# A change to a kernel

A Trainium2 kernel in raw Bass. Each change is traced through the code before it is run; then its result is given, and at the end why.

## The inputs

From the reference program:

~~~python
D_MODEL = 1024
BATCH = 1
SEQ = 512
DEPTH = 1
CHUNK = 64
MIX_WIDTH = D_MODEL
A_HEADS = 8
A_KV_HEADS = 2
A_HEAD_DIM = 64
A_WIDTH = A_HEADS * A_HEAD_DIM
WINDOW = 128
WINDOW_CHUNKS = max(1, round(WINDOW / CHUNK))
B_HEADS = 4
B_KEY_DIM = 128
B_VAL_DIM = 128
B_WIDTH = B_HEADS * B_VAL_DIM
ROPE_BASE = 10000.0
GN_EPS = 1e-5
REL_BUCKETS = 32
REL_MAX_DIST = 128
N_GROUPS = 4
EXPERTS_PER_GROUP = 4
N_EXPERTS = N_GROUPS * EXPERTS_PER_GROUP
TOP_K_IN_GROUP = 2
D_EXPERT = 512
RMS_EPS = 1e-6
IN_SPLITS = [A_WIDTH, A_KV_HEADS * A_HEAD_DIM, A_KV_HEADS * A_HEAD_DIM,
             B_HEADS * B_KEY_DIM, B_HEADS * B_KEY_DIM, B_WIDTH, B_WIDTH]
IN_COLS = sum(IN_SPLITS)
kernel_name = "hymba_swa_sink_retention_hier_moe"
_drawn_inputs = setup_inputs
def setup_inputs(seed: int = 0) -> dict:
    key = jax.random.key(seed)
    ks = jax.random.split(key, 17)
    f = jnp.float32
    nrm = lambda k, shape, s: jax.random.normal(k, shape, f) * s
    return {
        "x": nrm(ks[0], (BATCH, SEQ, D_MODEL), 1.0),
        "norm1_g": 1.0 + nrm(ks[1], (DEPTH, D_MODEL), 0.01),
        "w_in": nrm(ks[2], (DEPTH, D_MODEL, IN_COLS), D_MODEL ** -0.5),
        "attn_sinks": nrm(ks[3], (DEPTH, A_HEADS), 0.5),
        "rel_bias": nrm(ks[4], (REL_BUCKETS, A_HEADS), 0.5),
        "ret_gn_g": 1.0 + nrm(ks[5], (DEPTH, B_WIDTH), 0.01),
        "w_out": nrm(ks[6], (DEPTH, MIX_WIDTH, D_MODEL), MIX_WIDTH ** -0.5),
        "norm2_g": 1.0 + nrm(ks[7], (DEPTH, D_MODEL), 0.01),
        "router_group_w": nrm(ks[8], (DEPTH, D_MODEL, N_GROUPS), D_MODEL ** -0.5),
        "router_group_b": nrm(ks[9], (DEPTH, N_GROUPS), 0.01),
        "router_expert_w": nrm(ks[10], (DEPTH, D_MODEL, N_EXPERTS), D_MODEL ** -0.5),
        "router_expert_b": nrm(ks[11], (DEPTH, N_EXPERTS), 0.01),
        "w_gate": nrm(ks[12], (DEPTH, N_EXPERTS, D_MODEL, D_EXPERT), D_MODEL ** -0.5),
        "w_up": nrm(ks[13], (DEPTH, N_EXPERTS, D_MODEL, D_EXPERT), D_MODEL ** -0.5),
        "w_down": nrm(ks[14], (DEPTH, N_EXPERTS, D_EXPERT, D_MODEL), D_EXPERT ** -0.5),
        "final_norm_g": 1.0 + nrm(ks[15], (D_MODEL,), 0.01),
    }
def setup_inputs(seed=0):
    import zlib
    import numpy as np
    out = dict(_drawn_inputs(seed))
    spreads = {}
    factors = {'norm1_g': 3.044,
     'attn_sinks': 64.0,
     'ret_gn_g': 5.344,
     'norm2_g': 4.455,
     'router_group_b': 36.768,
     'router_expert_b': 16.765,
     'final_norm_g': 32.846}
    for name, (base, spread) in spreads.items():
        noise = np.random.default_rng([zlib.crc32(name.encode()), seed]).standard_normal(out[name].shape)
        drawn = base * np.exp(spread * noise) if base else spread * noise
        out[name] = __import__('jax').numpy.asarray(drawn.astype(out[name].dtype))
    for name, factor in factors.items():
        out[name] = (out[name] * factor).astype(out[name].dtype)
    return out
~~~

## The kernel

This version passes the check below. Parts that the changes do not touch are left out, as marked.

~~~python
from contextlib import ExitStack
import math
import numpy as np
import concourse.bass as bass
from concourse import mybir
P = 128
ALU = mybir.AluOpType
ACT = mybir.ActivationFunctionType
F32 = mybir.dt.float32
F32R = mybir.dt.float32r
I32 = mybir.dt.int32
BF16 = mybir.dt.bfloat16
AX_X = mybir.AxisListType.X
D = 1024
S = 512
T = S // P
# ... lines 17 to 20 left out
N_GROUPS, PER_GROUP = 4, 4
E = N_GROUPS * PER_GROUP
F = 512
KF = F // P
N_LOGITS = N_GROUPS + E
# ... lines 26 to 79 left out
def build(nc, x, norm1_g, w_in, attn_sinks, rel_bias, ret_gn_g, w_out, norm2_g, rg_w, rg_b, re_w, re_b,
          w_gate, w_up, w_down, final_g, table, out):
    ctx = ExitStack()
    with ctx:
# ... lines 84 to 103 left out
        rbias, _ = sb("rbias", N_LOGITS)
        rw, _ = sb("rw", KD * N_LOGITS)
# ... lines 106 to 116 left out
        ps = ctx.enter_context(nc.psum_tensor("ps", [P, 8, 512], F32))
# ... lines 118 to 149 left out
        gain_cols = over[:, T * N_LOGITS:T * N_LOGITS + 2 * KD].bitcast(F32)
# ... lines 151 to 162 left out
        lg = over[:, 0:T * N_LOGITS].bitcast(F32).rearrange("p (t g j) -> p t g j", t=T, j=PER_GROUP)
# ... lines 164 to 175 left out
        sum_sq, rms, eps = stat[:, 0:12], stat[:, 12:24], stat[:, 44:46]
# ... lines 177 to 217 left out
        h2_ready, h2_out, x2_turned, x2_copied, lg_ready, half_done = (
            sem(n) for n in ("h2_ready", "h2_out0", "x2_turned", "x2_copied", "lg_ready", "half_done"))
# ... lines 220 to 290 left out
        def _(sp):
# ... lines 292 to 335 left out
            for n in range(RING2):
# ... lines 337 to 341 left out
                elif n == O_P // GRAN:
                    sp.wait_ge(lg_ready, 2 * T)
# ... lines 344 to 381 left out
        def _(pool):
# ... lines 383 to 407 left out
            pool.dma_start(rbias[:, 0:N_GROUPS], bass.AP(rg_b.tensor, 0, [[0, P], [1, N_GROUPS]])).then_inc(rbias_in, 16)
            pool.dma_start(rbias[:, N_GROUPS:], bass.AP(re_b.tensor, 0, [[0, P], [1, E]])).then_inc(rbias_in, 16)
# ... lines 410 to 500 left out
        def _(act):
# ... lines 502 to 522 left out
            def root_mean_square(c, bank=None):
# ... lines 524 to 530 left out
                nc.scalar.activation(rms[:, c:c + 1], sum_sq[:, c:c + 1], ACT.Sqrt, bias=eps[:, 0:1],
# ... lines 532 to 582 left out
            def copy_x2(half, t):
                act.wait_ge(x2_turned, T * half + t + 1)
                if t >= 2:
                    act.wait_ge(lg_ready, T * half + t - 1)
                nc.scalar.copy(x2t[t % 2][:, 4 * half:4 * half + 4, :],
                               ps[:, 4 + t % 2, :].rearrange("p (k s) -> p k s", k=4)).then_inc(x2_copied, 1)
            def half_square(half, t):
# ... lines 590 to 599 left out
                else:
                    act.wait_ge(half_done, t + 1)
                    nc.scalar.activation(rms[:, T + t:T + t + 1], total, ACT.Sqrt, bias=half_mean[:, t:t + 1],
# ... lines 603 to 726 left out
        def _(dve):
            steps = [0]
            def step_done(ins):
                steps[0] += 1
                ins.then_inc(dve_step, 1)
                dve.wait_ge(dve_step, steps[0])
            def split_piece(g, piece):
                dve.wait_ge(hi_done, 4 * g + piece + 1)
                src, src_hi, dst = piece_views(g, piece)
                for cols, gain in gains(g, piece):
                    if gain is None:
                        ins = nc.vector.tensor_tensor(dst, src, src_hi.bitcast(F32), ALU.subtract)
                    elif g == 2:
                        ins = nc.vector.scalar_tensor_tensor(dst[:, cols], src[:, cols], gain, src_hi[:, cols].bitcast(F32),
                                                             ALU.mult, ALU.subtract)
                    else:
                        ins = nc.vector.scalar_tensor_tensor(dst, src, gain, src_hi.bitcast(F32), ALU.mult, ALU.subtract)
                ins.then_inc(lo_done, 1)
            def inv_rms(c):
                dve.wait_ge(root_done, c + 1)
                step_done(nc.vector.reciprocal(rms[:, c:c + 1], rms[:, c:c + 1]))
# ... lines 748 to 753 left out
            def norm1(t):
                inv_rms(t)
                nc.vector.tensor_scalar(h_buf[t], res_t[:, t, :], rms[:, t:t + 1], None, ALU.mult).then_inc(h_ready, 1)
# ... lines 757 to 787 left out
            def softmax_logits(u):
# ... lines 789 to 794 left out
                for half in range(2):
                    sc = ps[:, 4 + half, 0:2 * WIN].rearrange("p (h j) -> p h j", h=2)
                    ins = nc.vector.scalar_tensor_tensor(
                        prob_pairs[:, half, :, CHUNK + j0:], sc[:, :, j0:], A_DIM ** -0.5,
                        bias_pairs[:, half, 2 * kv:2 * kv + 2, j0:], ALU.mult, ALU.add)
# ... lines 800 to 802 left out
                step_done(nc.vector.tensor_scalar(neg_max, neg_max, -1.0, None, ALU.mult))
                nc.vector.tensor_tensor(sink_d, sinks[:, heads], neg_max, ALU.add).then_inc(logit_ready, 1)
            def softmax_denom(u):
                dve.wait_ge(exp_done, 4 * (u + 1))
                dve.wait_ge(sink_exp, u + 1)
                step_done(nc.vector.tensor_tensor(denom, p_sum, sink_d, ALU.add))
                step_done(nc.vector.reciprocal(r_denom, denom))
            def attention_out(u):
# ... lines 811 to 814 left out
                nc.vector.tensor_tensor(mix[:, t, 256 * kv:256 * kv + 256].rearrange("p (h c) -> p h c", h=4),
                                        ps[:, 6, 0:256].rearrange("p (h c) -> p h c", h=4),
                                        r_denom.unsqueeze(2).to_broadcast([P, 4, A_DIM]), ALU.mult).then_inc(mix_a, 1)
            def rotate(n):
# ... lines 819 to 828 left out
                nc.vector.tensor_tensor(rot.rearrange("p (h c) -> p h c", c=64), v8, cs, ALU.mult)
                step_done(nc.vector.tensor_tensor(rot_b.rearrange("p (h c) -> p h c", c=64), v8, sn, ALU.mult))
                nc.vector.tensor_tensor(ra[:, :, 0, :], ra[:, :, 0, :], rb[:, :, 1, :], ALU.subtract)
                nc.vector.tensor_tensor(ra[:, :, 1, :], ra[:, :, 1, :], rb[:, :, 0, :], ALU.add).then_inc(rot_ready, 1)
            def retention_mask(i):
# ... lines 834 to 837 left out
                for kt in range(T):
                    bank, c0 = ((4, 0), (5, 0), (6, 0), (6, 256))[kt]
                    near = min(2, T - kt) * P
                    ins = nc.vector.tensor_tensor(scm[:, SCM_OFF[kt]:SCM_OFF[kt] + near], ps[:, bank, c0:c0 + near],
                                                  decay[:, i, 0:near], ALU.mult)
                    for far in range(2, T - kt):
                        ins = nc.vector.scalar_tensor_tensor(
                            scm[:, SCM_OFF[kt] + far * P:SCM_OFF[kt] + (far + 1) * P],
                            ps[:, bank, c0 + far * P:c0 + (far + 1) * P], gamma_p ** (far - 1),
                            decay[:, i, P:2 * P], ALU.mult, ALU.mult)
                ins.then_inc(scm_ready, 1)
            def retention_out(i):
# ... lines 850 to 862 left out
                for t in range(T):
                    ins = nc.vector.tensor_scalar(dst[:, t, :], o[:, t, :], bn_mv[:, t, 0:1], gn_r[:, t:t + 1],
                                                  ALU.subtract, ALU.mult)
                step_done(ins)
                nc.vector.tensor_tensor(dst, dst, gb[:, :, (i % 2) * B_DIM:(i % 2 + 1) * B_DIM],
                                        ALU.mult).then_inc(mix_b, 1)
# ... lines 869 to 872 left out
            def norm2(t):
# ... lines 874 to 878 left out
                nc.vector.scalar_tensor_tensor(h2_buf[t % 2], res_t[:, t, :], rms[:, T + t:T + t + 1], gain2,
                                               ALU.mult, ALU.mult).then_inc(h2_ready, 1)
            for g, t in STEPS:
                k = (g - NA) * T + t
                if k == 0:
                    dve.wait_ge(rw_in, 32)
                    nc.vector.tensor_tensor(rw_v, rw_v, gain2_col.unsqueeze(2).to_broadcast([P, KD, N_LOGITS]),
                                            ALU.mult).then_inc(rw_scaled, 1)
                    window_mask()
                    dve.wait_ge(sinks_in, 16)
                    dve.wait_ge(keep_in, 16)
                    dve.wait_ge(cos_in, 4 * 16)
                    nc.vector.tensor_copy(upper_b, upper).then_inc(counts_set, 1)
                    nc.vector.memset(ones_b, 1.0).then_inc(counts_set, 1)
                    dve.wait_ge(counts_set, 2)
                if k in VALUE_SLOTS:
                    attention_out(VALUE_SLOTS.index(k))
                if k in TURN_SLOTS:
                    softmax_denom(TURN_SLOTS.index(k))
                if k in SCORE_SLOTS:
                    softmax_logits(SCORE_SLOTS.index(k))
                if k in ROTATE_SLOTS:
                    rotate(ROTATE_SLOTS.index(k))
                if g in VG_LAST:
                    pair = VG_LAST.index(g)
                    dve.wait_ge(silu_done, pair * T + t + 1)
                    nc.vector.tensor_tensor(gb[:, t, :], gb[:, t, :], gn_g[:, 256 * pair:256 * pair + 256],
                                            ALU.mult).then_inc(g_ready, 1)
                if k == MIX_A_SLOT:
                    mix_lo(0)
                if k in MASK_SLOTS:
                    retention_mask(MASK_SLOTS.index(k))
                if k in RET_VALUE_SLOTS:
                    retention_out(RET_VALUE_SLOTS.index(k))
                if k == MIX_B_SLOT:
                    mix_lo(1)
                    dve.wait_ge(meta_set, 3)
                    step_done(nc.vector.tensor_scalar(index_kt.rearrange("p (k t) f -> p k t f", k=2),
                                                      meta_rec[:, :, :, 0:2].rearrange("p t k f -> p k t f"),
                                                      -float(NO_ROW), None, ALU.add))
                    dve.wait_ge(rbias_in, 32)
                if g in (N1 - 3, N1 - 1):
                    cols = (g - N1 + 3) // 2
                    dve.wait_ge(mm_done, tile_value(g, t))
                    v = res_t[:, t, cols * 512:cols * 512 + 512]
                    nc.vector.tensor_tensor(v, v, ps[:, t, :], ALU.add).then_inc(x2_ready, 1)
                if g == N1 - 1 and t < T - 1:
                    norm2(t)
                if g < N1 - 1:
                    split_piece(g + 2, t)
                if (g, t) == (N1 - 2, T - 1):
                    for piece in range(2):
                        split_piece(N1 + 1, piece)
            def split(n, n12):
                dve.wait_ge(hi_done, n + (split_value(N1 + n12 + RING2) - n12 - RING2))
                nc.vector.tensor_tensor(lo(N1 + n12), raw(n12), hi(N1 + n12).bitcast(F32),
                                        ALU.subtract).then_inc(lo_done, 1)
            def r(o, *dims):
                n = math.prod(dims)
                v = route[:, o:o + n]
                if len(dims) == 2:
                    return v.rearrange("p (a b) -> p a b", a=dims[0])
                return v if len(dims) == 1 else v.rearrange("p (a b c) -> p a b c", a=dims[0], b=dims[1])
            top_1, eq_1, cm_1, hot_1 = r(160, T, 5), r(0, T, 5, 4), r(180, T, 5), r(200, T, 5, 4)
            lg_2, top_2, eq_2, cm_2, hot_2 = r(280, T, 4, 4), r(344, T, 4), r(0, T, 4, 4), r(180, T, 4), r(280, T, 4, 4)
            pair_hot, pair_kt = r(360, 2, T * E), r(360, 2 * T, E)
            g_exp, ratio, top_diff, g_sum, w_den = r(620, T, 4), r(636, T), r(540, T, 4), r(556, T), r(560, T)
            rank_kt, place_kt, picked, picked_kt, count = (
                r(564, 2 * T), r(572, 2 * T), r(0, 2, T * E), r(0, 2 * T, E), r(596, E))
            weight_kt = r(612, 2, T)
            weight_hi, weight_lo = act_hi[:, 3200:3200 + 2 * T], act_hi[:, 3208:3208 + 2 * T]
            quarters = r(144, E)
            g_hot = hot_1[:, :, 0, :]
            def rows_lo(b, wait):
                for a in range(2):
                    row_lo(xt[b][1][:, 4 * a:4 * a + 4, :], 4 + a, xt[b][0][:, 4 * a:4 * a + 4, :], x_hi, wait + a, x_lo)
            def first_max(values, top, eq, cm, hot, fours):
                shape = [P, T, fours, 4]
                step_done(nc.vector.tensor_reduce(top, values, AX_X, ALU.max))
                step_done(nc.vector.tensor_tensor(eq, values, top.unsqueeze(3).to_broadcast(shape), ALU.is_equal))
# ... lines 959 to 971 stand in the diff
            for k, hot in enumerate((hot_1[:, :, 1:, :], hot_2)):
                ins = nc.vector.tensor_tensor(pair_hot[:, k, :].rearrange("p (t g j) -> p t g j", t=T, g=4), hot,
                                              g_hot.unsqueeze(3).to_broadcast([P, T, 4, 4]), ALU.mult)
            nc.vector.memset(pair_any[:, T * E:], 0.0)
            step_done(ins)
            nc.vector.tensor_tensor(pair_any[:, 0:T * E], pair_hot[:, 0, :], pair_hot[:, 1, :], ALU.add).then_inc(pair_ready, 1)
            for f in range(2):
                nc.vector.tensor_tensor(records[:, :, :, f], pair_kt, index_kt[:, :, f:f + 1].to_broadcast([P, 2 * T, E]),
                                        ALU.mult)
            dve.wait_ge(rank_ready, 1)
            step_done(nc.vector.tensor_tensor(picked, pair_hot, ps[:, 6, 0:T * E].unsqueeze(1).to_broadcast([P, 2, T * E]),
                                              ALU.mult))
            step_done(nc.vector.tensor_reduce(rank_kt, picked_kt, AX_X, ALU.add))
            for c in range(0, 2 * T, 2):
                nc.vector.tensor_tensor(at_rank[:, c:c + 2, :], order.unsqueeze(1).to_broadcast([P, 2, P]),
                                        rank_kt[:, c:c + 2].unsqueeze(2).to_broadcast([P, 2, P]),
                                        ALU.is_equal).then_inc(onehot_ready, 1)
            dve.wait_ge(lists_made, 1)
            nc.vector.tensor_scalar(meta_v[:, :, 0:2], ps[:, 7, 0:2 * E].rearrange("p (e f) -> p e f", f=2), float(NO_ROW),
                                    None, ALU.add).then_inc(lists_ready, 1)
            nc.vector.tensor_tensor(g_exp, lg[:, :, 0, :], top_1[:, :, 0:1].to_broadcast([P, T, 4]), ALU.subtract)
            step_done(nc.vector.tensor_tensor(top_diff, top_2, top_1[:, :, 1:], ALU.subtract))
            step_done(nc.vector.tensor_tensor(top_diff, top_diff, g_hot, ALU.mult))
            nc.vector.tensor_reduce(ratio, top_diff, AX_X, ALU.add).then_inc(gate_d, 1)
            for piece in range(2, 4):
                split_piece(N1 + 1, piece)
            step_done(nc.vector.tensor_copy(count, ps[:, 6, T * E:(T + 1) * E]))
            step_done(nc.vector.tensor_scalar(quarters, count, float(QUARTER), None, ALU.is_gt))
            for i in (2, 3):
                step_done(nc.vector.scalar_tensor_tensor(quarters, count, float(QUARTER * i), quarters,
                                                         ALU.is_gt, ALU.add))
            nc.vector.tensor_copy(meta_v[:, :, 3:4], quarters.unsqueeze(2))
            dve.wait_ge(gate_e, 1)
            step_done(nc.vector.tensor_reduce(g_sum, g_exp, AX_X, ALU.add))
            step_done(nc.vector.scalar_tensor_tensor(w_den, ratio, 1.0, g_sum, ALU.add, ALU.mult))
            step_done(nc.vector.reciprocal(weight_kt[:, 0, :], w_den))
            step_done(nc.vector.tensor_tensor(weight_kt[:, 1, :], weight_kt[:, 0, :], ratio, ALU.mult))
            step_done(nc.vector.tensor_copy(weight_hi, r(612, 2 * T)))
            step_done(nc.vector.tensor_tensor(weight_lo, r(612, 2 * T), weight_hi.bitcast(F32), ALU.subtract))
            for f, part in ((2, weight_hi), (3, weight_lo)):
                nc.vector.tensor_tensor(records[:, :, :, f], pair_kt,
                                        part.bitcast(F32).unsqueeze(2).to_broadcast([P, 2 * T, E]),
                                        ALU.mult).then_inc(weights_set, 1)
            rows_lo(0, 1)
            split(2, 2)
            dve.wait_ge(weights_made, 1)
            nc.vector.tensor_reduce(meta_v[:, :, 2:3].bitcast(F32), ps[:, 3, 0:2 * E].rearrange("p (e f) -> p e f", f=2)
                                    .unsqueeze(2), AX_X, ALU.add).then_inc(info_made, 1)
            step_done(nc.vector.tensor_tensor(picked, pair_hot, slot_base.unsqueeze(1).to_broadcast([P, 2, T * E]),
                                              ALU.mult))
            step_done(nc.vector.tensor_reduce(place_kt, picked_kt, AX_X, ALU.add))
            step_done(nc.vector.scalar_tensor_tensor(place_kt, rank_kt, float(E), place_kt, ALU.mult, ALU.add))
            w_f = meta_out[:, :].bitcast(F32).rearrange("p (t k f) -> p k t f", t=T, k=2)
            nc.vector.tensor_copy(w_f[:, :, :, 2], weight_kt)
            nc.vector.tensor_copy(slot_idx[:, :].rearrange("p (t k) -> p k t", k=2),
                                  place_kt.rearrange("p (k t) -> p k t", k=2)).then_inc(slots_ready, 1)
            flags = [r(208 + 64 * i, UNITS) for i in range(2)]
            for i in range(1, S // P):
                ins = nc.vector.tensor_scalar(flags[0][:, (i - 1) * E:i * E], count, float(P * i),
                                              None, ALU.is_gt)
            step_done(ins)
            nc.vector.tensor_copy(over[:, 0:UNITS], flags[0])
            step_done(nc.vector.memset(over[:, UNITS:UNITS + 1], 0))
            shift, cur = 1, 0
            while shift < UNITS:
                a, b = flags[cur], flags[1 - cur]
                nc.vector.tensor_copy(b[:, 0:shift], a[:, 0:shift])
                step_done(nc.vector.tensor_tensor(b[:, shift:], a[:, shift:], a[:, 0:UNITS - shift], ALU.add))
                shift, cur = 2 * shift, 1 - cur
            nc.vector.tensor_copy(over[:, UNITS + 1:2 * UNITS + 1], flags[cur]).then_inc(over_set, 1)
            def step(b, e, last=False):
                for c in range(2 if last else PER_E):
                    split(e * PER_E + 4 + c, (4 + PER_E * b + c) % RING2)
                    if c == 0 and not last:
                        rows_lo(1 - b, e * 2 + 3)
                    if c == 1:
                        dve.wait_ge(silu_ready, e + 1)
                        dve.wait_ge(mm_done, e * PER_E + used_value(N1 + 3))
                        nc.vector.tensor_tensor(hid[:, :], silu_g[:, :], ps[:, 1, :], ALU.mult).then_inc(hid_ready, 1)
                    if c == (1 if last else 2):
# ... lines 1052 to 1058 left out
            def gate_unit(r, e, c):
                dve.wait_ge(ov_act, c * 4 + 2)
                nc.vector.tensor_tensor(hid[:, :], silu_g[:, :], ps[:, 1, :], ALU.mult).then_inc(ov_dve, 1)
            def norm_out(t):
                dve.wait_ge(root_done, 2 * T + t + 1)
                r_rms = rms[:, 2 * T + t:2 * T + t + 1]
# ... lines 1065 to 1069 left out
                nc.vector.scalar_tensor_tensor(v, v, r_rms, gain2, ALU.mult, ALU.mult).then_inc(o_final, 1)
            def add_rows(t):
                v = res_t[:, t, :]
                dve.wait_ge(y_in[t], 32)
                nc.vector.tensor_tensor(v, v, raw(t)[:, 0:D], ALU.add).then_inc(y_added, 1)
                dve.wait_ge(y_added, t + 1)
                return nc.vector.tensor_tensor(v, v, raw(t)[:, D:2 * D], ALU.add)
# ... lines 1077 to 1082 left out
            def finish_with_last():
                for t in range(T):
                    nc.vector.tensor_scalar(tokens[:, t:t + 1], meta[:, 4 * (E - 1):4 * (E - 1) + 1], -float(t * P), None,
                                            ALU.add).then_inc(tokens_set, 1)
# ... lines 1087 to 1092 left out
                for t in range(T + 1):
                    if t < T:
# ... lines 1095 to 1097 left out
                        nc.vector.tensor_tensor(v, v, ps[:, 2 * (t % 2):2 * (t % 2) + 2, :], ALU.add).then_inc(x3_ready, 1)
# ... lines 1099 to 1104 left out
        def _(pe):
# ... lines 1106 to 1113 left out
            def keep_clock(n, bank):
                w = hi(N1)
                for _ in range(n):
                    nc.tensor.matmul(ps[:, bank, :], w[:, 0:P], w[:, 0:SEG], start=True, stop=True)
# ... lines 1118 to 1246 left out
                         ).then_inc(m_turned, 1)
            def turn_x2(n):
                half, t = n // T, n % T
                pe.wait_ge(x2_ready, n + 1)
                if n >= 2:
                    pe.wait_ge(x2_copied, n - 1)
                turn(4 + t % 2, [res_t[:, t, (4 * half + i) * P:(4 * half + i + 1) * P] for i in range(4)]
                     ).then_inc(x2_turned, 1)
            def logits(n):
                half, t = n // T, n % T
                if n == 0:
                    pe.wait_ge(rw_scaled, 1)
                pe.wait_ge(x2_copied, n + 1)
                for k in range(4 * half, 4 * half + 4):
                    ins = nc.tensor.matmul(ps[:, 6, t * N_LOGITS:(t + 1) * N_LOGITS], x2t[t % 2][:, k, :], rw_v[:, k, :],
                                           start=(n == 0 and k == 0), stop=(n == 2 * T - 1 and k == KD - 1),
                                           skip_group_check=True)
                ins.then_inc(lg_ready, 1)
            def tile_product(g, t):
                if t == 0 and g >= 2:
                    pe.wait_ge(lo_done, split_value(g))
                if g < 2:
                    for k in range(4):
                        w = [as_chunks(v)[:, k, t * P:(t + 1) * P] for v in (hi(g), lo(g))]
                        kk = 4 * g + k
                        if t == 0:
                            pe.wait_ge(lo_done, 4 * g + k + 1)
                        ins = triple(ps[:, t, :], w[0], w[1], ht_hi[:, kk, :], ht_lo[:, kk, :],
                                     False, k == 3)
                elif g == 2:
                    w = [as_chunks(v, 256) for v in (hi(g), lo(g))]
                    c0 = t // 2 * P
                    for k in range(4 * (t % 2), 4 * (t % 2) + 4):
                        ins = triple(ps[:, 4 + t // 2, :], w[0][:, k, c0:c0 + P], w[1][:, k, c0:c0 + P],
                                     ht_hi[:, k, :], ht_lo[:, k, :], k == 0, k == KD - 1)
                else:
                    half = (g - NA) % 2 if g < NA + NB else (g - NA - NB) % 2
                    if g == 3:
                        pe.wait_ge(qkv_copied, t + 1)
                    elif g in (5, 9):
                        pe.wait_ge(rot_ready, (g - 5) + t + 1)
                    elif g == 7:
                        pe.wait_ge(silu_done, t + 1)
                    elif g == N1 - 4:
                        pe.wait_ge(m_lo, t + 1)
                    elif g == N1 - 3:
                        pe.wait_ge(m_lo, T + t + 1)
                    elif g == N1 - 2:
                        pe.wait_ge(x2_ready, t + 1)
                    tok = slice(t * P, (t + 1) * P)
                    for k in range(4):
                        kk = 4 * half + k
                        ins = triple(ps[:, t, :], ht_hi[:, kk, tok], ht_lo[:, kk, tok],
                                     as_chunks(hi(g))[:, k, :], as_chunks(lo(g))[:, k, :],
                                     half == 0 and k == 0, half == 1 and k == 3)
                ins.then_inc(mm_done, 1)
            pe.wait_ge(h_lo, 2 * T)
            for g, t in STEPS:
                k = (g - NA) * T + t
                tile_product(g, t)
                if k == TURN_V_SLOT:
                    turn_v()
                if k in VALUE_SLOTS:
                    values(VALUE_SLOTS.index(k))
                if k in TURN_SLOTS:
                    turn_prob(TURN_SLOTS.index(k))
                if k in SCORE_SLOTS:
                    scores(SCORE_SLOTS.index(k))
                if k == MIX_A_SLOT:
                    turn_mix(0)
                if k in RET_VALUE_SLOTS:
                    retention_values(RET_VALUE_SLOTS.index(k))
                if k in RET_SCORE_SLOTS:
                    retention_scores(RET_SCORE_SLOTS.index(k))
                if k in ROT_SLOTS:
                    turn_rot(ROT_SLOTS.index(k))
                if k == MIX_B_SLOT:
                    turn_mix(1)
                if (g, t) in TURN_X2_STEPS:
                    turn_x2(TURN_X2_STEPS.index((g, t)))
# ... lines 1327 to 1337 stand in the diff
            pair_v = pair_any.rearrange("p (t e) -> p t e", e=E)
            nc.tensor.matmul(rank, upper_b, pair_v, start=True, stop=False)
            for t in range(T):
                ins = nc.tensor.matmul(rank[:, t + 1:, :], ones_b, pair_v[:, t:t + 1, :].to_broadcast([P, T - t, E]),
                                       start=False, stop=(t == T - 1))
            ins.then_inc(rank_ready, 1)
            keep_clock(6, 0)
            def list_fields(bank, f):
                for c in range(2 * T):
                    if f == 0:
                        pe.wait_ge(onehot_ready, c // 2 + 1)
                    ins = nc.tensor.matmul(ps[:, bank, 0:2 * E].rearrange("p (e f) -> p e f", f=2), at_rank[:, c, :],
                                           records[:, c, :, f:f + 2], start=(c == 0), stop=(c == 2 * T - 1))
                return ins
            list_fields(7, 0).then_inc(lists_made, 1)
            keep_clock(14, 0)
            def turn_rows(b, in_wait, bank_wait):
                pe.wait_ge(rows_in[b], in_wait)
                pe.wait_ge(x_lo, bank_wait)
                for a in range(2):
                    turn(4 + a, [x_rows[b][:, (4 * a + i) * P:(4 * a + i + 1) * P] for i in range(4)]
                         ).then_inc(x_turned, 1)
            def product(bank, acts, k0, n, n12, start, stop):
                pe.wait_ge(lo_done, n + (split_value(N1 + n12 + RING2) - n12 - RING2))
                for k in range(4):
                    ins = triple(ps[:, bank, :], acts[0][:, k0 + k, :], acts[1][:, k0 + k, :],
                                 as_chunks(hi(N1 + n12))[:, k, :], as_chunks(lo(N1 + n12))[:, k, :],
                                 start and k == 0, stop and k == 3)
                ins.then_inc(mm_done, 1)
            def step(b, e, first=False, last=False):
                n = e * PER_E + 2
                def at(c):
                    return n + c, (2 + PER_E * b + c) % RING2
                if not first:
                    pe.wait_ge(hid_ready, e)
                product(1, xt[b], 0, *at(0), True, False)
                if not last:
                    turn_rows(1 - b, e * 8 + (16 + 8 * b), e * 2 + 2)
                product(1, xt[b], 4, *at(1), False, True)
                if not last:
                    pe.wait_ge(x_lo, e * 2 + 4)
                    pe.wait_ge(silu_ready, e + 1)
                    product(0, xt[1 - b], 0, *at(2), True, False)
                if last:
                    keep_clock(11, 7)
                pe.wait_ge(hid_ready, e + 1)
                if not first:
                    pe.wait_ge(hid_lo, e)
                turn(6, [hid[:, i * P:(i + 1) * P] for i in range(4)]).then_inc(hid_turned, 1)
                if not last:
                    product(0, xt[1 - b], 4, *at(3), False, True)
                if last:
                    keep_clock(7, 7)
                pe.wait_ge(hid_lo, e + 1)
                if not first:
                    pe.wait_ge(y_scaled, e * 2)
                c = 2 if last else 4
                product(2, hid_t, 0, *at(c), True, True)
                product(3, hid_t, 0, *at(c + 1), True, True)
            pe.wait_ge(rows_in[0], 16)
            for a in range(2):
                turn(4 + a, [x_rows[0][:, (4 * a + i) * P:(4 * a + i + 1) * P] for i in range(4)]).then_inc(x_turned, 1)
            pe.wait_ge(weights_set, 2)
            list_fields(3, 2).then_inc(weights_made, 1)
            keep_clock(2, 0)
            pe.wait_ge(x_lo, 1)
            product(0, xt[0], 0, 0, 0, True, False)
            pe.wait_ge(x_lo, 2)
            product(0, xt[0], 4, 1, 1, False, True)
            step(0, 0, first=True)
            step(1, 1)
            with pe.Fori(1, E // 2 - 1) as q:
                for b in range(2):
                    step(b, q * 2 + b)
            step(0, E - 2)
            step(1, E - 1, last=True)
            def multiply_unit(r, e, c):
                pe.wait_ge(ov_rows, c * 16 + 16)
                for a in range(2):
                    ins = turn(4 + a, [x_rows[0][:, (4 * a + i) * P:(4 * a + i + 1) * P] for i in range(4)])
# ... lines 1418 to 1433 left out
            def place_last():
                keep_clock(5, 7)
# ... lines 1436 to 1490 left out
~~~

## The check

Each version is built for the chip and then run in the instruction-level simulator with its race detector on. The run must end, and the outputs must be finite and agree with the reference within bounds. A version can fail by a data race, a semaphore race, a deadlock, NaN or inf, wrong values, a read of memory that it has not written, or a refusal by the build. The simulator fills memory that was never written with NaN and refuses most reads of bytes that still belong to an earlier tile.

## Change 1, to the kernel above

~~~diff
--- before.py
+++ after.py
@@ -959,13 +959,15 @@
                 step_done(nc.vector.tensor_tensor(eq, eq, desc[:, 0:fours, :].unsqueeze(1).to_broadcast(shape), ALU.mult))
                 step_done(nc.vector.tensor_reduce(cm, eq, AX_X, ALU.max))
                 step_done(nc.vector.tensor_tensor(hot, eq, cm.unsqueeze(3).to_broadcast(shape), ALU.is_equal))
+            def scale_logits(t):
+                dve.wait_ge(lg_ready, T + t + 1)
+                return nc.vector.scalar_tensor_tensor(lg[:, t, :, :].rearrange("p g j -> p (g j)"),
+                                                      ps[:, 6, t * N_LOGITS:(t + 1) * N_LOGITS], rms[:, T + t:T + t + 1],
+                                                      rbias[:, :], ALU.mult, ALU.add)
+            for t in range(T - 1):
+                scale_logits(t)
             norm2(T - 1)
-            dve.wait_ge(lg_ready, 2 * T)
-            for t in range(T):
-                ins = nc.vector.scalar_tensor_tensor(lg[:, t, :, :].rearrange("p g j -> p (g j)"),
-                                                     ps[:, 6, t * N_LOGITS:(t + 1) * N_LOGITS], rms[:, T + t:T + t + 1],
-                                                     rbias[:, :], ALU.mult, ALU.add)
-            step_done(ins)
+            step_done(scale_logits(T - 1))
             first_max(lg, top_1, eq_1, cm_1, hot_1, 5)
             step_done(nc.vector.scalar_tensor_tensor(lg_2, hot_1[:, :, 1:, :], -1e30, lg[:, :, 1:, :], ALU.mult, ALU.add))
             first_max(lg_2, top_2, eq_2, cm_2, hot_2, 4)
@@ -1327,11 +1329,10 @@
                 if (g, t) in LOGIT_STEPS:
                     logits(LOGIT_STEPS.index((g, t)))
             pe.wait_ge(lo_done, split_value(N1))
-            keep_clock(4, 0)
             turn_x2(2 * T - 1)
             keep_clock(4, 0)
             logits(2 * T - 1)
-            keep_clock(15, 0)
+            keep_clock(16, 0)
             pe.wait_ge(pair_ready, 1)
             pe.wait_ge(counts_set, 2)
             rank = ps[:, 6, 0:(T + 1) * E].rearrange("p (t e) -> p t e", e=E)
~~~

### Trace

1. Diff in order.
 - DVE hunk: `scale_logits(t)` is added. It waits on `lg_ready` at `T + t + 1`, reads `ps[:, 6, 20t:20t+20]`, `rms[:, T + t]` and `rbias`, and writes `lg[:, t]` in `over`.
 - DVE hunk: calls for t = 0, 1, 2 now stand before `norm2(T - 1)`. The call for t = 3 stands after it under `step_done`. The single `dve.wait_ge(lg_ready, 2 * T)` goes.
 - PE hunk: `keep_clock(4, 0)` before `turn_x2(2 * T - 1)` goes.
 - PE hunk: the last `keep_clock(15, 0)` becomes `keep_clock(16, 0)`, on bank 0.

2. Numbers for `lg_ready`. `T = 512 // 128 = 4` and `N_LOGITS = 4 + 16 = 20`. `logits(n)` takes `half, t = n // 4, n % 4` and increments `lg_ready` once, on its last matmul. So n = 4 brings it to 5 and finishes token tile 0, n = 5 brings 6 for tile 1, n = 6 brings 7 for tile 2, and n = 7 brings 8 for tile 3. The new waits are 5, 6, 7 and 8. Each matches the call that adds the second half of that tile's sums. The Trainium skill's TensorE page states that matmuls start and complete in program order, so a count of 7 means all matmuls of n = 0..6 are complete. The values read are final sums for each tile, since later calls write other columns.

3. Are the other operands ready for t = 0..2? `rms[:, T + t]` is the reciprocal used by `norm2(t)`. The loop calls `norm2(t)` for `g == N1 - 1 and t < T - 1`, so tiles 0, 1 and 2 are handled before the new code. Lines 874 to 878 are left out, but the printed consumer in `norm2` reads the same column `rms[:, T + t:T + t + 1]`, so the value must be made before it. For t = 3 the read still follows `norm2(T - 1)`. `rbias` was waited for with `dve.wait_ge(rbias_in, 32)` at `MIX_B_SLOT`. These inputs close.

4. Is the destination free? `lg` is `over[:, 0:80]` and `gain_cols` starts at column 80, so the two are disjoint. The later reader `first_max(lg, ...)` follows `step_done(scale_logits(3))`. The writes of t = 0..2 are on the same queue ahead of it, and in the old form too only the last of four ops carried the increment. ScalarE and VectorE queues are strict FIFO, and the wait for the last op's completion covers the earlier ones. Closed by that `step_done`.

5. Can the early wait on 7 deadlock? `logits(6)` needs `x2_copied` at 7. That copy needs `x2_turned` at 7 and `lg_ready` at `4 + 2 - 1 = 5`. `turn_x2(6)` needs `x2_ready` at 7, which DVE posts at step `(N1 - 1, 2)`, earlier on its queue. Nothing printed on that chain needs `norm2(3)`. `logits(6)` stands before `turn_x2(7)` in the PE program if `LOGIT_STEPS` covers it; that list is left out. No printed cycle appears.

6. The removed and resized `keep_clock` calls. They write bank 0 only. The last DVE reader of bank 0 in this phase is the x2 add for t = 0 at `g = N1 - 1`, which posts `x2_ready` 5. The surviving `keep_clock(4, 0)` comes after `turn_x2(7)` and its `pe.wait_ge(x2_ready, 8)`, so that read is behind it. `keep_clock(16, 0)` adds one matmul to the same bank, and `product(0, ...)` later opens with start. These hunks close.

7. What shares bank 6 with the new reads? The old wait of 8 placed every DVE read of bank 6 after every `logits` matmul. The new reads do not have that. Take t = 2: DVE passes at `lg_ready` 7 and reads `ps[:, 6, 40:60]`. PE's next writer is `logits(7)`, matmuls into `ps[:, 6, 60:80]`. The columns are disjoint but the bank is the same, and all four partition quadrants are used on both sides. Does anything make `logits(7)` wait for the read?

8. Waits ahead of `logits(7)` on PE: `lo_done` at `split_value(N1)`, `x2_ready` at 8 in `turn_x2(7)`, `x2_copied` at 6 there, then `x2_copied` at 8. DVE posts `x2_ready` 8 with the add at step `(N1 - 1, 3)`, inside the `STEPS` loop and ahead of `scale_logits(0)`. So that token does not carry the read. `split_piece` increments in the loop also precede it.

9. Through ScalarE: `copy_x2(1, 3)` waits `x2_turned` at 8 and `lg_ready` at `4 + 3 - 1 = 6`. Both are PE increments. The first new signals DVE gives after the reads are in `norm2(3)` and the later `step_done`, and `logits(7)` waits on neither. The `scale_logits(0..2)` ops themselves carry no increment at all. The write by `logits(7)` is therefore unordered with the read for t = 2.

10. Other trips. For t = 0 DVE passes at 5; `logits(5)`, `logits(6)` and `logits(7)` may each still be ahead in bank 6 as far as that wait says. `logits(7)` is unordered with it for the same reason as in step 9. For t = 1 the same holds with `logits(7)`. For t = 3 the wait is 8 and all writes are complete. Afterwards the `rank` matmul with start in bank 6 waits for `pair_ready`, which follows the four `scale_logits` reads on DVE, so it is ordered after every read.

11. Does the disjointness of columns save it? The Trainium skill's PSUM page says a TensorE write and a VectorE read in one bank and quadrant collide even at different addresses, that the chip does not arbitrate, and that the guard has to be by bank and quadrant. The neighbouring code for banks 4 and 5 follows that: `turn_x2(n)` waits for the copy of the previous tenant of the same bank. Timing may often separate the two, as PE must first do four transposes, four filler matmuls and wait for a ScalarE copy while DVE does three 20-column ops. That gap is no ordering, and DVE may reach the reads later.

12. Weighing. Values, deadlock, operand readiness and the filler matmuls show no fault in the printed lines. The remaining place is bank 6: reads of tiles 0 to 2 by VectorE against the matmuls of `logits(7)`, with no semaphore path from the reads to the matmuls. The expected first failure is a report of a PSUM bank conflict there; the short window and disjoint columns are the only reason for doubt.

Verdict before the run: it fails with a data race (chance of passing: 20 in 100).

### Result

The version failed with a data race.

~~~text
PsumBankConflict: PSUM bank conflict (core 0): DVE READ(ps) and the earlier PE WRITE(ps) both use PSUM bank 6, partitions 0-31, and nothing orders them: the earlier instruction is PE instruction #1137 and engine DVE is only synchronized with PE instructions through #1133.
Prior Instruction I-4120 :  PE Matmult out=[dt.float32@ps_set+3112:[[4096, 128], [1, 20]]] in=[dt.float32@rw_60_set+140:[[160, 128], [1, 20]], dt.float32@arena_55_set+23424:[[27648, 128], [1, 128]]] start_tensor_calc=False stop_tensor_calc=False tile_size=(128, 128) tile_position=(0, 0)  update:S[lg_ready]++1
Current Instruction I-2379 : DVE TensorScalarPtr wait:S[lg_ready]>=5 out=[dt.float32@over_65_set:[[97, 128], [1, 20]]] in=[dt.float32@ps_set+3072:[[4096, 128], [1, 20]], dt.float32@stat_57_set+16:[[48, 128], [1, 1]], dt.float32@rbias_59_set:[[20, 128], [1, 20]]] op0=AluOpType.mult reverse0=False op1=AluOpType.add reverse1=False apply_transpose=False is_tensor_scalar_addr=False is_scalar_tensor_tensor=True is_tensor_tensor_scan=False negate_second_output=False 
~~~

## Why change 1 failed

Another version passed the same check. Against the failing version:

~~~diff
--- before.py
+++ after.py
@@ -959,15 +959,13 @@
                 step_done(nc.vector.tensor_tensor(eq, eq, desc[:, 0:fours, :].unsqueeze(1).to_broadcast(shape), ALU.mult))
                 step_done(nc.vector.tensor_reduce(cm, eq, AX_X, ALU.max))
                 step_done(nc.vector.tensor_tensor(hot, eq, cm.unsqueeze(3).to_broadcast(shape), ALU.is_equal))
-            def scale_logits(t):
-                dve.wait_ge(lg_ready, T + t + 1)
-                return nc.vector.scalar_tensor_tensor(lg[:, t, :, :].rearrange("p g j -> p (g j)"),
-                                                      ps[:, 6, t * N_LOGITS:(t + 1) * N_LOGITS], rms[:, T + t:T + t + 1],
-                                                      rbias[:, :], ALU.mult, ALU.add)
-            for t in range(T - 1):
-                scale_logits(t)
             norm2(T - 1)
-            step_done(scale_logits(T - 1))
+            dve.wait_ge(lg_ready, 2 * T)
+            for t in range(T):
+                ins = nc.vector.scalar_tensor_tensor(lg[:, t, :, :].rearrange("p g j -> p (g j)"),
+                                                     ps[:, 6, t * N_LOGITS:(t + 1) * N_LOGITS], rms[:, T + t:T + t + 1],
+                                                     rbias[:, :], ALU.mult, ALU.add)
+            step_done(ins)
             first_max(lg, top_1, eq_1, cm_1, hot_1, 5)
             step_done(nc.vector.scalar_tensor_tensor(lg_2, hot_1[:, :, 1:, :], -1e30, lg[:, :, 1:, :], ALU.mult, ALU.add))
             first_max(lg_2, top_2, eq_2, cm_2, hot_2, 4)
~~~

The failing read is `scale_logits(0)`: it waits only for `lg_ready` 5, then reads `ps+3072`, columns 0 to 19 of bank 6 (6 × 512 = 3072). The PE write is at `ps+3112`, column 40, which is tile 2. Its weight offset 140 is k = 7 (7 × 20) and it increments `lg_ready`, so it is the last matmul of `logits(6)`, the one that brings the count to 7. DVE is synchronized with PE only through #1133, and this matmul is #1137. The gap is the four matmuls k = 4 to 7 of `logits(6)`. A wait for 5 says nothing about it, and no DVE signal after the read is awaited before it. The columns are disjoint, but the bank and quadrant are shared.

The rule comes from the message and from the Trainium skill's PSUM page: guard by bank and quadrant, not by address.

The repair restores `dve.wait_ge(lg_ready, 2 * T)`, a wait for 8, ahead of all four reads. Every `logits` matmul is then complete, which cures the fault; the next bank 6 writer, `rank`, waits for `pair_ready`. The skill page says an overlap on the chip raises an error and mostly gives the reader wrong data, so a chip is exposed too whenever the two coincide (not run).

The trace in hindsight. The forecast was right. Steps 7 to 11 decided it: same bank, disjoint columns, no path from the reads to the later matmuls. The weighing in step 12 is narrower than the result: it names only `logits(7)`, while the message names the read for t = 0 against `logits(6)`, a pair step 10 had listed. Step 10 also listed `logits(5)`; synchronization through #1133, the PE instruction just before the four matmuls of `logits(6)`, covers it; which wait brings that synchronization cannot be told from the printed lines. Steps 3 and 5 rested partly on left-out lines. The passing version keeps both `keep_clock` edits, so the closure of step 6 stands in the simulator. The timing gap offered as a doubt in step 11 did not hide the conflict.

To carry over. When one wait for a whole accumulation is split into per-tile waits so reads can start early, check whether the later tiles' matmuls write the same PSUM bank and quadrant; disjoint columns do not order or protect the reads.
